# A change to a kernel

A Trainium2 kernel in raw Bass. Each change is traced through the code before it is run; then its result is given, and at the end why.

## The inputs

From the reference program:

~~~python
D_MODEL = 1024
BATCH = 1
SEQ = 256
DEPTH = 2
DEC_BATCH = 1
DEC_SEQ = 256
PAST_LEN = 128
SSD_EXPAND = 2
D_INNER = SSD_EXPAND * D_MODEL
SSD_HEAD_DIM = 64
SSD_HEADS = D_INNER // SSD_HEAD_DIM
SSD_GROUPS = 8
SSD_STATE = 128
SSD_CHUNK = 128
D_CONV = 5
GN = SSD_GROUPS * SSD_STATE
CONV_DIM = D_INNER + 2 * GN
ATTN_HEAD_DIM = 64
HEADS_PER_GROUP = 8
DILATION_GROUPS = ((128, 1), (512, 4), (2048, 16))
ATTN_HEADS = HEADS_PER_GROUP * len(DILATION_GROUPS)
ATTN_WIDTH = ATTN_HEADS * ATTN_HEAD_DIM
ATTN_OUT_WIDTH = HEADS_PER_GROUP * ATTN_HEAD_DIM
REL_BUCKETS = 32
REL_MAX_DISTANCE = 1024
PEER_HEADS = 8
PEER_N_KEYS = 128
PEER_EXPERTS = PEER_N_KEYS * PEER_N_KEYS
PEER_KEY_DIM = 256
PEER_HALF = PEER_KEY_DIM // 2
PEER_TOPK = 16
PEER_TOKEN_BLOCK = 128
RMS_EPS = 1e-6
OFF_XBC = D_INNER
OFF_DT = OFF_XBC + CONV_DIM
OFF_Q = OFF_DT + 2 * SSD_HEADS
OFF_K = OFF_Q + ATTN_WIDTH
OFF_V = OFF_K + ATTN_WIDTH
OFF_GATE = OFF_V + ATTN_WIDTH
_drawn_inputs = setup_inputs
def setup_inputs(seed: int = 0) -> dict:
    key = jax.random.key(seed)
    ks = jax.random.split(key, 24)
    f32 = jnp.float32
    nrm = lambda k, shape, scale: jax.random.normal(k, shape, f32) * scale
    dt0 = jnp.exp(jax.random.uniform(ks[7], (DEPTH, 2, SSD_HEADS), f32, np.log(1e-3), np.log(1e-1)))
    return {
        'x_prompt': nrm(ks[0], (BATCH, SEQ, D_MODEL), 1.0),
        'x_sample': nrm(ks[1], (DEC_BATCH, DEC_SEQ, D_MODEL), 1.0),
        'rel_bias': nrm(ks[2], (REL_BUCKETS, ATTN_HEADS), 0.5),
        'norm1_w': 1.0 + nrm(ks[3], (DEPTH, D_MODEL), 0.05),
        'w_in': nrm(ks[4], (DEPTH, D_MODEL, IN_COLS), D_MODEL ** -0.5),
        'conv_w': nrm(ks[5], (DEPTH, D_CONV, CONV_DIM), D_CONV ** -0.5),
        'conv_b': nrm(ks[6], (DEPTH, CONV_DIM), 0.01),
        'A_log': jnp.log(jax.random.uniform(ks[8], (DEPTH, 2, SSD_HEADS), f32, 1.0, 16.0)),
        'dt_bias': dt0 + jnp.log(-jnp.expm1(-dt0)),
        'D_skip': 1.0 + nrm(ks[9], (DEPTH, SSD_HEADS), 0.1),
        'ssd_norm_w': 1.0 + nrm(ks[10], (DEPTH, D_INNER), 0.05),
        'w_ssd_out': nrm(ks[11], (DEPTH, D_INNER, D_MODEL), D_INNER ** -0.5),
        'w_attn_out': nrm(ks[12], (DEPTH, ATTN_OUT_WIDTH, D_MODEL), ATTN_OUT_WIDTH ** -0.5),
        'w_out': nrm(ks[13], (DEPTH, D_MODEL, D_MODEL), D_MODEL ** -0.5),
        'norm2_w': 1.0 + nrm(ks[14], (DEPTH, D_MODEL), 0.05),
        'w_query': nrm(ks[15], (DEPTH, D_MODEL, PEER_HEADS * PEER_KEY_DIM), D_MODEL ** -0.5),
        'sub_keys': nrm(ks[16], (DEPTH, 2, PEER_N_KEYS, PEER_HALF), PEER_HALF ** -0.5),
        'expert_u': nrm(ks[17], (DEPTH, PEER_EXPERTS, D_MODEL), D_MODEL ** -0.5),
        'expert_v': nrm(ks[18], (DEPTH, PEER_EXPERTS, D_MODEL), PEER_HEADS ** -0.5),
        'final_norm_w': 1.0 + nrm(ks[19], (D_MODEL,), 0.05),
    }
def setup_inputs(seed=0):
    import zlib
    import numpy as np
    out = dict(_drawn_inputs(seed))
    spreads = {}
    factors = {}
    for name, (base, spread) in spreads.items():
        noise = np.random.default_rng([zlib.crc32(name.encode()), seed]).standard_normal(out[name].shape)
        drawn = base * np.exp(spread * noise) if base else spread * noise
        out[name] = __import__('jax').numpy.asarray(drawn.astype(out[name].dtype))
    for name, factor in factors.items():
        out[name] = (out[name] * factor).astype(out[name].dtype)
    return out
~~~

## The kernel

This version passes the check below. Parts that the changes do not touch are left out, as marked.

~~~python
from contextlib import ExitStack
import numpy as np
import concourse.bass as bass
from concourse import mybir
F32 = mybir.dt.float32
F32R = mybir.dt.float32r
BF16 = mybir.dt.bfloat16
U32 = mybir.dt.uint32
ALU = mybir.AluOpType
ACT = mybir.ActivationFunctionType
AX = mybir.AxisListType.X
P = 128
D = 1024
KD = D // P
SEQ = 256
NSEQ = 2
T = NSEQ * SEQ
NT = T // P
DEPTH = 2
D_INNER = 2048
GROUPS = 8
RH = 4
HD = 64
SSD_HEADS = 32
CONV = 5
CONV_DIM = D_INNER + 2 * GROUPS * P
ATTN_WIDTH = 1536
NG = 3
WINDOWS = ((128, 1), (512, 4), (2048, 16))
REL_BUCKETS = 32
REL_MAX = 1024
PH = 8
TOPK = 16
ROWS = 4
COLS = 4
CANDS = ROWS * TOPK + (TOPK - ROWS) * COLS
EXPERT_TILES = 128
EPS = 1e-6
OFF_XBC = D_INNER
OFF_DT = OFF_XBC + CONV_DIM
OFF_Q = OFF_DT + 2 * SSD_HEADS
OFF_K = OFF_Q + ATTN_WIDTH
OFF_V = OFF_K + ATTN_WIDTH
OFF_GATE = OFF_V + ATTN_WIDTH
NEG = -1e30
UNIT = KD * P
SLOTS = 7
CREDIT = 16
STRIPES = 8
BLOCKS = 4
PHASES = (("ssd", GROUPS, (0, 1, 2, 3, 4, 5)), ("att", 4, (0, 1, 2, 3, 4, 5, 6, 2, 3)), ("mrg", 8, (0, 1, 2, 3, 4)),
          ("out", 1, (0, 1, 2, 3, 4, 5, 6, 2)), ("qry", PH // 2, (0, 1, 2, 3, 4, 5)),
          ("pre", BLOCKS, (0, 1)), ("val", BLOCKS, (3, 4, 5, 6)), ("peer", (STRIPES - 1) * BLOCKS, (0, 1, 2, 0, 3, 4, 5, 6)))
NAMES = [q[0] for q in PHASES]
UNITS = sum(i * len(n) for _, i, n in PHASES)
BASE = {}
LOADS = {}
_u = 0
_per_slot = [0] * SLOTS
for _name, _i, _n in PHASES:
    BASE[_name] = _u
    LOADS[_name] = list(_per_slot)
# ... lines 63 to 65 left out
SLOT_LOADS = list(_per_slot)
def last_user(name, j):
    k = NAMES.index(name)
    slot = PHASES[k][2][j]
    for jj in range(j - 1, -1, -1):
        if PHASES[k][2][jj] == slot:
            return BASE[name] + jj
    for back in range(1, len(PHASES) + 1):
        pn, it, slots = PHASES[(k - back) % len(PHASES)]
        for jj in range(len(slots) - 1, -1, -1):
            if slots[jj] == slot:
                return BASE[pn] + (it - 1) * len(slots) + jj - (UNITS if k - back < 0 else 0)
    raise ValueError(name)
SPLIT = {}
# ... lines 80 to 83 left out
SPLITS = _u
SPLIT_PEER = (0, 1, 2, 4, 3, 5, 6, 7)
LOAD_PEER = (0, 1, 2, 4, 5, 3, 6, 7)
PW_N1, PW_N2, PW_CONV = 0, 8, 16
PW_DTB = PW_CONV + GROUPS * 32
PW_ALOG = PW_DTB + 64
PW_KEYS = PW_ALOG + 64
PW_WDT = PW_KEYS + 256
PW = PW_WDT + KD * 64
C_ID, C_LE, C_GE, C_ONE, C_MF, C_MB, C_I16, C_IOTA = 0, 128, 256, 384, 512, 768, 1024, 1040
CW = C_IOTA + 144
RW = 2 * SEQ
def t5_bucket(rel):
    half = REL_BUCKETS // 2
    exact = half // 2
    n = np.abs(rel)
    large = exact + (np.log(np.maximum(n, 1) / exact) / np.log(REL_MAX / exact) * (half - exact)).astype(np.int32)
    large = np.minimum(large, half - 1)
    return np.where(rel > 0, half, 0) + np.where(n < exact, n, large)
def constants():
    c = np.zeros((P, CW), np.float32)
    i = np.arange(P)
    c[:, C_ID:C_ID + P] = np.eye(P)
    c[:, C_LE:C_LE + P] = i[:, None] <= i[None, :]
    c[:, C_GE:C_GE + P] = i[:, None] >= i[None, :]
    c[:, C_ONE:C_ONE + P] = 1.0
    c[:, C_MF:C_MF + P] = np.where(i[None, :] >= i[:, None], 0.0, NEG)
    c[:, C_MB + P:C_MB + 2 * P] = np.where(i[None, :] <= i[:, None], 0.0, NEG)
    c[:, C_I16:C_I16 + 16] = np.arange(16)
    c[:, C_IOTA:C_IOTA + 144] = np.arange(144)
    return c
def bias_constants():
    d = np.arange(RW) - (SEQ - 1)
    hot = (t5_bucket(d)[None, :] == np.arange(REL_BUCKETS)[:, None]).astype(np.float32)
    mask = np.full((NG * 8, RW), NEG, np.float32)
    for g, (win, dil) in enumerate(WINDOWS):
        ok = (d % dil == 0) & (np.abs(d // dil) <= (win // 2) // dil)
        mask[g * 8:(g + 1) * 8, ok] = 0.0
    out = np.zeros((56, RW), np.float32)
    out[0:32] = hot
    out[32:56] = mask
    return out
class Count:
    def __init__(self, sem, per_layer, before=0):
        self.sem, self.per_layer, self.before = sem, per_layer, before
    def at(self, layer, n):
        return layer * self.per_layer + (n + self.before)
def spread(ap, axis, n):
    s = ap.unsqueeze(axis)
    shape = list(s.shape)
    shape[axis] = n
    return s.broadcast_to(shape)
def build(nc, x_prompt, x_sample, consts, biases, rel, par, w_ssd, w_att, w_mrg, w_out, w_qry, w_u, w_v,
          w_final, y_prompt, y_sample):
    with ExitStack() as ctx:
        at_byte = {}
        def sb(name, shape, dt=F32):
            t = ctx.enter_context(nc.sbuf_tensor(name, shape, dt))
            at_byte[name] = nc.sbuf_base - int(np.prod(shape[1:])) * (2 if dt is BF16 else 4)
            return t
        def part(name, ap):
            shape = list(ap.shape)
            return nc.alloc_sbuf_tensor_at(name, shape, F32R, offset=at_byte[ap.tensor.name] + 4 * ap.offset)
        def sem(name):
            return ctx.enter_context(nc.semaphore(name))
        def count(name, per_layer, before=0):
            return Count(sem(name), per_layer, before)
        a_dram = nc.dram_tensor("a_rows", [2, SSD_HEADS, T], F32).ap()
        r_dram = nc.dram_tensor("bias_rows", [NG * 8, RW], F32).ap()
        bias_dram = nc.dram_tensor("bias_tiles", [4, 2, P, 6, SEQ], F32).ap()
        bank = [ctx.enter_context(nc.psum_tensor(f"bank{i}", [P, 512], F32)) for i in range(4)]
        routes = ctx.enter_context(nc.psum_tensor("banks4to7", [P, 4, 512], F32))
        def pb(i):
            return bank[i][:, :] if i < 4 else routes[:, i - 4, :]
# ... lines 158 to 174 left out
        WORDS = 21300
# ... lines 176 to 211 left out
        E = cut(8, 768)
# ... lines 213 to 223 left out
        BM = cut(2, 6, SEQ)
# ... lines 225 to 256 left out
        CV = cut(NT, PH, TOPK)
        ID = [cut(NT, PH, TOPK) for _ in range(2)]
# ... lines 259 to 264 left out
        Gs = [yT, cut(16, T)]
        gh = [cut(T) for _ in range(4)]
        ghh = [cut(T) for _ in range(4)]
        hi_u = [spare[0][:, :], spare[1][:, :]]
        hi_v = [late[:, 0:UNIT], late[:, UNIT:2 * UNIT], pr[:, 0:UNIT], cut(UNIT)]
        hi_u = [part(f"hi_u{n}", a) for n, a in enumerate(hi_u)]
        hi_v = [part(f"hi_v{n}", a) for n, a in enumerate(hi_v)]
        lo = [part(f"lo{n}", ring[n][:, :]) for n in range(7)]
        y_hi, y_lo = part("y_hi", yh), part("y_lo", yT[:, :, :])
        m_hi, m_lo = part("m_hi", mTh), part("m_lo", mT)
        hT_hi, hT_lo = part("hT_hi", hTh), part("hT_lo", hT[:, :, :])
# ... lines 276 to 322 left out
        TK = 18
# ... lines 324 to 327 left out
        CH = STRIPES * BLOCKS * 8
        h_eq, h_ok, h_mm, G_ok = (count(n, CH) for n in ("h_eq", "h_ok", "h_mm", "G_ok"))
        h0_mm, hid_ok, gh0_m = count("h0_mm", 16), count("hid_ok", 16, 4), count("gh0_m", 16)
        u_mm, u_ge, gh_m = (count(n, EXPERT_TILES - 16, b) for n, b in (("u_mm", 0), ("u_ge", 2), ("gh_m", 0)))
        gh_hi, gh_ok = count("gh_hi", EXPERT_TILES), count("gh_ok", EXPERT_TILES)
        w_hi, w_lo = count("w_hi", SPLITS), count("w_lo", SPLITS)
        hh_ok, hl_ok = count("hh_ok", 16), count("hl_ok", 16)
        yh_ok, yl_ok, mh_ok, ml_ok = (count(n, k) for n, k in (("yh_ok", 16), ("yl_ok", 16), ("mh_ok", 8), ("ml_ok", 8)))
        v_mm, v_add = count("v_mm", 256), count("v_add", 256, 2)
        f_w, f_ss, f_v, f_sq, f_x, f_ok, f_out = (sem(n) for n in ("f_w", "f_ss", "f_v", "f_sq", "f_x", "f_ok", "f_out"))
        block = ctx.enter_context(nc.Block())
        def wait_alone(e, c, layer, n):
            value = c.at(layer, n)
            e.compute_val(value)
            e.wait_ge(cst_in, 16)
            e.wait_ge(c.sem, value)
        def h_piece(h, n):
            return h[:, 4 * (n % 2):4 * (n % 2) + 4, (n // 2) * P:(n // 2 + 1) * P]
        def loaded(e, l, name, i, j):
            slots = PHASES[NAMES.index(name)][2]
            s = slots[j]
            first, each = LOADS[name][s], slots.count(s)
            e.wait_ge(w_in[s], (l * SLOT_LOADS[s] + i * each + (first + slots[:j].count(s) + 1)) * 16)
        def split_no(name, i, j):
            slots = PHASES[NAMES.index(name)][2]
            if name == "peer":
                j = SPLIT_PEER.index(j)
            return i * (4 if name == "mrg" else len(slots)) + (SPLIT[name] + j)
        def places(name, j):
            slot = PHASES[NAMES.index(name)][2][j]
            return slot, hi_v[slot - 3] if name == "val" or (name == "peer" and j >= 4) else hi_u[j % 2]
        @block.sync
        def _(sp):
            sp.dma_start(cst[:, :], consts).then_inc(cst_in, 16)
            sp.dma_start(x[:, 0:2, :], x_prompt.rearrange("b (t p) d -> p (b t) d", p=P)).then_inc(x_in, 16)
            sp.dma_start(x[:, 2:4, :], x_sample.rearrange("b (t p) d -> p (b t) d", p=P)).then_inc(x_in, 16)
            def load(src, j, free_at):
                sp.compute_val(src.offset)
                if free_at is not None:
                    sp.compute_val(free_at)
                    sp.wait_ge(cst_in, 16)
                    sp.wait_ge(slot_free.sem, free_at)
                sp.dma_start(ring[j][:, :], src).then_inc(w_in[j], 16)
            def phase(l, name, unit, order=None):
                _, iters, slots = PHASES[NAMES.index(name)]
                n = len(slots)
                order = order or range(n)
                for j in order:
                    u = last_user(name, j)
                    load(unit(0, j), slots[j], slot_free.at(l, u + 1) if u >= -CREDIT else None)
                if iters > 1:
                    with sp.Fori(1, iters) as i:
                        for j in order:
                            earlier = [jj for jj in range(j) if slots[jj] == slots[j]]
                            if earlier:
                                u = i * n + (BASE[name] + earlier[-1])
                            else:
                                last = max(jj for jj in range(n) if slots[jj] == slots[j])
                                u = (i - 1) * n + (BASE[name] + last)
                            load(unit(i, j), slots[j], slot_free.at(l, u + 1))
            with sp.Fori(0, DEPTH) as l:
                phase(l, "ssd", lambda i, j: w_ssd[l, i, j])
                phase(l, "att", lambda i, j: w_att[l, i, j])
                phase(l, "mrg", lambda i, j: w_mrg[l, i, j])
                phase(l, "out", lambda i, j: w_out[l, j])
                tiles = w_u.rearrange("l b j p u -> l (b j) p u")
                phase(l, "qry", lambda i, j: tiles[l, i * 2 + j // 3] if j % 3 == 2 else w_qry[l, i, j // 3 * 2 + j % 3])
                phase(l, "pre", lambda i, j: tiles[l, i * 2 + (8 + j)])
                phase(l, "val", lambda i, j: w_v[l, i, j])
                phase(l, "peer", lambda i, j: w_u[l, i + BLOCKS, j] if j < 4 else w_v[l, i + BLOCKS, j - 4], LOAD_PEER)
            yp = y_prompt.rearrange("b (t p) d -> p (b t) d", p=P)
            ys = y_sample.rearrange("b (t p) d -> p (b t) d", p=P)
            for tt in range(NT):
                sp.wait_ge(f_ok, tt + 1)
                dst = yp[:, tt, :] if tt < 2 else ys[:, tt - 2, :]
                sp.dma_start(dst, fin[tt % 2]).then_inc(f_out, 16)
                sp.wait_ge(f_out, 16 * (tt + 1))
        @block.gpsimd
        def _(pool):
# ... lines 407 to 418 left out
            with pool.Fori(0, DEPTH) as l:
# ... lines 420 to 422 left out
                def spread_rows(g):
                    return (aBC, spread(a_dram[:, bass.ds(g * RH, RH), :].rearrange("d h t -> d (h t)"), 0, P))
                def low(name, i, j):
                    slot, hi = places(name, j)
                    pool.wait_ge(w_hi.sem, w_hi.at(l, split_no(name, i, j) + 1))
                    nc.gpsimd.tensor_tensor(lo[slot][:, :], ring[slot][:, :], hi[:, :], ALU.subtract).then_inc(w_lo.sem, 1)
                dst, src = spread_rows(0)
                wait_alone(pool, aT_out, l, 16)
                pool.dma_start(dst.rearrange("p d h t -> p d (h t)"), src).then_inc(bc_in.sem, 16)
                def add_squares(g):
                    for i in range(2):
                        pool.wait_ge(sq_ok.sem, sq_ok.at(l, g * 2 + (i + 1)))
                        pool.wait_ge(sq_sum.sem, sq_sum.at(l, g * 2 + (i + 1)))
                        nc.gpsimd.tensor_tensor(sqsum, sqsum, sq[i], ALU.add).then_inc(sq_sum.sem, 1)
                low("ssd", 0, 0)
                low("ssd", 0, 1)
                def group(g, more):
                    for j in range(2, 6):
                        low("ssd", g, j)
                    if more:
                        dst, src = spread_rows(g + 1)
                        pool.compute_val(src.offset)
                        wait_alone(pool, arg, l, g * 8 + 8)
                        pool.dma_start(dst.rearrange("p d h t -> p d (h t)"), src).then_inc(bc_in.sem, 16)
                    low("ssd", g + 1, 0)
                    low("ssd", g + 1, 1)
                    add_squares(g)
# ... lines 450 to 452 left out
                def bias_tiles(hp):
                    return BM.rearrange("p q h k -> p q (h k)"), bias_dram[hp].rearrange("q p h k -> p q (h k)")
# ... lines 455 to 457 left out
                def pair(hp, more):
                    for j in range(2, 9):
                        low("att", hp, j)
                    low("att", hp + 1, 0)
                    low("att", hp + 1, 1)
                    if more:
                        dst, src = bias_tiles(hp + 1)
                        pool.compute_val(src.offset)
                        wait_alone(pool, s_v, l, hp * 8 + 8)
                        pool.dma_start(dst, src).then_inc(bm_in.sem, 16)
# ... lines 468 to 474 left out
                    low("mrg", c + 1, 1)
                for j in range(2, 8):
                    low("out", 0, j)
                with pool.Fori(0, PH // 2) as h2:
                    for n in range(6):
                        low("qry", h2, n)
                with pool.Fori(0, BLOCKS) as b:
                    for n in range(2):
                        low("pre", b, n)
                with pool.Fori(0, BLOCKS) as b:
                    for n in range(4):
                        low("val", b, n)
                with pool.Fori(0, (STRIPES - 1) * BLOCKS) as blk:
                    for n in SPLIT_PEER:
                        low("peer", blk, n)
                src = par[l + 1]
                pool.compute_val(src.offset)
                wait_alone(pool, v_mm, l, 256)
                pool.dma_start(pr[:, :], src).then_inc(par_in.sem, 16)
            pool.wait_ge(par_in.sem, 16 * (DEPTH + 1))
            pool.wait_ge(v_add.sem, v_add.at(DEPTH, 0))
            pool.dma_start(wfin, w_final.partition_broadcast(P)).then_inc(f_w, 16)
            pool.wait_ge(f_w, 16)
        @block.tensor
        def _(pe):
            pe.sem_inc(slot_free.sem, CREDIT - 1)
            pe.wait_ge(cst_in, 16)
            pe.wait_ge(rel_in, 48)
            pe.matmul(pb(0)[0:NG * 8, :], rel_w[0:REL_BUCKETS], hot_rel[0:REL_BUCKETS], start=True, stop=True).then_inc(rel_mm, 1)
            def project(l, name, i, j, out, rhs, n=KD):
                loaded(pe, l, name, i, j)
                for k in range(n):
                    mm = pe.matmul(out, ring[j][:, k * P:(k + 1) * P], rhs[:, k, :], start=k == 0, stop=k == n - 1)
                    if k == 0:
                        mm.then_inc(slot_free.sem, 1)
                return mm
            def product3(out, a, b, start, stop):
                return [pe.matmul(out, a[p], b[q], start=start and n == 0, stop=stop and n == 2)
                        for n, (p, q) in enumerate(((0, 0), (0, 1), (1, 0)))]
            def project3(l, name, i, j, out, high=hT_hi, low=hT_lo, start=True, stop=True, k0=0):
                slot, hi = places(name, j)
                pe.wait_ge(w_lo.sem, w_lo.at(l, split_no(name, i, j) + 1))
                for k in range(KD):
                    cols = slice(k * P, (k + 1) * P)
                    mm = product3(out, (hi[:, cols], lo[slot][:, cols]), (high[:, k0 + k, :], low[:, k0 + k, :]),
                                  start and k == 0, stop and k == KD - 1)
                    if k == 0:
                        mm[0].then_inc(slot_free.sem, 1)
                return mm[-1]
            def norm(l, w):
                for tt in range(NT):
                    pe.wait_ge(n_xn.sem, n_xn.at(l, 4 * w + tt + 1))
                    if tt >= 2:
                        pe.wait_ge(hT_ok.sem, hT_ok.at(l, 8 * w + 2 * (tt - 1)))
                    for half in range(2):
                        out = pb(2 * (tt % 2) + half)
                        for k in range(4):
                            kk = 4 * half + k
                            mm = pe.transpose(out[:, k * P:(k + 1) * P], xn[tt % 2][:, kk * P:(kk + 1) * P], ident)
                        mm.then_inc(n_tr.sem, 1)
            with pe.Fori(0, DEPTH) as l:
# ... lines 536 to 558 left out
                with pe.Fori(0, GROUPS) as g:
                    for j in range(4):
                        if j == 2:
                            pe.wait_ge(y_v.sem, y_v.at(l, g * 2))
                        project3(l, "ssd", g, j, pb(j)).then_inc(c_mm.sem, 1)
                    for i in range(2):
                        pe.wait_ge(z_s.sem, z_s.at(l, g * 2 + i - 1))
                        project3(l, "ssd", g, 4 + i, pb(4 + i)).then_inc(z_mm.sem, 1)
                    for s in range(NSEQ):
                        pe.wait_ge(c_s.sem, c_s.at(l, g * 4 + 2))
# ... lines 569 to 593 left out
                pe.wait_ge(z_s.sem, z_s.at(l, 2 * GROUPS))
                pe.matmul(pb(4), ones, sqsum, start=True, stop=True).then_inc(r_mm.sem, 1)
                wait_alone(pe, y_v, l, 2 * GROUPS)
                wait_alone(pe, r_ok, l, 1)
                with pe.Fori(0, 4) as hp:
                    pe.wait_ge(o_ok.sem, o_ok.at(l, hp))
                    for u in range(9):
                        if u >= 4:
                            if u % 2 == 0:
                                pe.wait_ge(p_evA.sem, p_evA.at(l, hp * 5 + (u - 4) // 2 + 1))
                            else:
                                pe.wait_ge(p_evV.sem, p_evV.at(l, hp * 4 + (u - 4) // 2 + 1))
                        project3(l, "att", hp, u, pb(u % 4)).then_inc(p_mm.sem, 1)
                    pe.wait_ge(p_evA.sem, p_evA.at(l, hp * 5 + 5))
                    pe.wait_ge(p_evV.sem, p_evV.at(l, hp * 4 + 4))
# ... lines 609 to 622 left out
                    pe.wait_ge(vt_ok.sem, vt_ok.at(l, hp * 3 + 3))
                    def values(js):
                        j, s = js // 2, js % 2
                        pe.wait_ge(t_evA.sem, t_evA.at(l, hp * 6 + (3 * js + 4) // 2))
                        pe.wait_ge(t_evV.sem, t_evV.at(l, hp * 6 + (3 * js + 3) // 2))
                        for q in range(6):
                            g, kt = q // 2, q % 2
                            mm = pe.matmul(pb(0)[64 * j:64 * j + 64, s * SEQ:(s + 1) * SEQ],
                                           vtok[g][:, 2 * s + kt, 64 * j:64 * j + 64],
                                           PTt[js % 2][:, q * SEQ:(q + 1) * SEQ], start=(q == 0), stop=(q == 5))
                        mm.then_inc(o_mm.sem, 1)
# ... lines 634 to 653 left out
                with pe.Fori(0, 4) as c2:
                    for h in range(2):
                        c, b = c2 * 2 + h, 4 * h
                        pe.wait_ge(mT_ok.sem, mT_ok.at(l, c - 1))
                        project3(l, "mrg", c, 0, pb(b)).then_inc(ga_mm.sem, 1)
                        project3(l, "mrg", c, 1, pb(b + 1)).then_inc(gb_mm.sem, 1)
                        pe.wait_ge(yl_ok.sem, yl_ok.at(l, 8))
                        project3(l, "mrg", c, 2, pb(b + 2), y_hi, y_lo, stop=False)
                        pe.wait_ge(yl_ok.sem, yl_ok.at(l, 16))
                        project3(l, "mrg", c, 3, pb(b + 2), y_hi, y_lo, start=False, k0=8).then_inc(pa_mm.sem, 1)
                        project(l, "mrg", c, 4, pb(b + 3), oT, n=4).then_inc(pb_mm.sem, 1)
                for k in range(KD):
                    pe.wait_ge(ml_ok.sem, ml_ok.at(l, k + 1))
                    pe.wait_ge(w_lo.sem, w_lo.at(l, split_no("out", 0, k) + 1))
                    slot, hi = places("out", k)
                    for n in range(8):
# ... lines 670 to 679 left out
                with pe.Fori(0, PH // 2) as h2:
                    for hh in range(2):
                        for s in range(2):
                            if s == 0:
                                pe.wait_ge(hid_ok.sem, hid_ok.at(l, h2 * 2 + hh - 1))
                            project3(l, "qry", h2, 3 * hh + s, pb(2 * hh + s)).then_inc(q_mm.sem, 1)
                        pe.wait_ge(q_sv.sem, q_sv.at(l, h2 * 4 + 2 * hh - 2))
                        for s in range(2):
# ... lines 688 to 692 left out
                            mm.then_inc(q_s.sem, 1)
                        project3(l, "qry", h2, 3 * hh + 2, pb(2 * hh)).then_inc(h0_mm.sem, 1)
                pe.wait_ge(hid_ok.sem, hid_ok.at(l, 8))
                pe.wait_ge(g_ok.sem, g_ok.at(l, 1))
# ... lines 697 to 700 left out
                wait_alone(pe, gt_ok, l, 7)
                def outer(l, base, c):
                    pe.wait_ge(h_ok.sem, h_ok.at(l, base + (c + 1)))
                    for t in range(16):
                        mm = pe.matmul(routes[:, 2 * (c % 2) + t // 8, 64 * (t % 8):64 * (t % 8) + 48],
                                       Bh[c % 2][:, :, t], A3[c % 2][:, :, :, t], start=True, stop=True)
                    mm.then_inc(h_mm.sem, 1)
                with pe.Fori(0, BLOCKS) as b:
                    for c in range(8):
                        outer(l, b * 8, c)
                        if c % 4 == 1:
                            n = c // 4
                            pe.wait_ge(hid_ok.sem, hid_ok.at(l, b * 2 + (7 + n)))
                            project3(l, "pre", b, n, pb(n)).then_inc(h0_mm.sem, 1)
                def values(n, j):
                    tt, nh = n // 2, n % 2
                    tok, cols = slice(tt * P, (tt + 1) * P), slice(nh * 512, (nh + 1) * 512)
                    return product3(pb(2 + n % 2), (gh_h[j][:, tok], gh_l[j][:, tok]),
                                    (hi_v[j][:, cols], lo[3 + j][:, cols]), j == 0, j == 3)
                def block_values(name, i, j0, blk, after):
                    for n in range(2):
                        pe.wait_ge(v_add.sem, v_add.at(l, blk * 8 + n - 1))
                        for j in range(3):
                            if n == 0:
                                pe.wait_ge(w_lo.sem, w_lo.at(l, split_no(name, i, j0 + j) + 1))
                                pe.wait_ge(gh_ok.sem, gh_ok.at(l, blk * 4 + (j + 1)))
                            mm = values(n, j)
                            if n == 0 and j == 0:
                                mm[0].then_inc(slot_free.sem, 1)
                    pe.wait_ge(w_lo.sem, w_lo.at(l, split_no(name, i, j0 + 3) + 1))
                    pe.wait_ge(gh_ok.sem, gh_ok.at(l, blk * 4 + 4))
                    for n in range(8):
                        if n < 2:
                            mm = values(n, 3)
                        else:
                            pe.wait_ge(v_add.sem, v_add.at(l, blk * 8 + n - 1))
                            for j in range(4):
                                mm = values(n, j)
                                if n == 7 and j < 3:
                                    mm[-1].then_inc(slot_free.sem, 1)
                        mm[-1].then_inc(v_mm.sem, 1)
                        after(n)
                with pe.Fori(0, BLOCKS) as b:
                    block_values("val", b, 0, b, lambda n: outer(l, b * 8 + BLOCKS * 8, n))
                def block(blk, more):
                    base = blk * 8 + BLOCKS * 8
                    i = blk - BLOCKS
                    for j in range(4):
                        pe.wait_ge(u_ge.sem, u_ge.at(l, i * 4 + j - 1))
                        project3(l, "peer", i, j, pb(j % 2)).then_inc(u_mm.sem, 1)
                        if more:
                            outer(l, base, j)
                    block_values("peer", i, 4, blk, lambda n: outer(l, base, 4 + n // 2) if more and n % 2 else None)
# ... lines 754 to 758 left out
        def _(act):
# ... lines 760 to 763 left out
            def norm(l, w):
                if w == 0:
                    act.wait_ge(v_add.sem, v_add.at(l, 0))
                else:
                    act.wait_ge(x_mid.sem, x_mid.at(l, 8))
# ... lines 769 to 774 left out
                for n in range(8):
                    act.wait_ge(hT_ok.sem, hT_ok.at(l, 8 * w + (n + 1)))
                    act.activation(h_piece(hT_hi, n), h_piece(hT, n), ACT.Copy).then_inc(hh_ok.sem, 1)
            act.wait_ge(x_in, 32)
            with act.Fori(0, DEPTH) as l:
                def high(name, i, j):
                    slot, hi = places(name, j)
                    loaded(act, l, name, i, j)
                    act.activation(hi[:, :], ring[slot][:, :], ACT.Copy).then_inc(w_hi.sem, 1)
                norm(l, 0)
                high("ssd", 0, 0)
# ... lines 786 to 793 left out
                    def decay(n):
                        act.wait_ge(arg.sem, arg.at(l, g * 8 + (n + 1)))
                        act.activation(E[:, n, :], E[:, n, :], ACT.Exp).then_inc(ex.sem, 1)
                    def centre(j):
                        act.wait_ge(c_mm.sem, c_mm.at(l, g * 4 + (j + 1)))
                        act.activation(cx[j], pb(j), ACT.Identity, bias=gp[:, 8 * j + 5:8 * j + 6],
                                       scale=gp[:, 8 * j + 2:8 * j + 3]).then_inc(c_acc.sem, 1)
                    def silu(j):
                        act.wait_ge(c_ok.sem, c_ok.at(l, g * 4 + (j + 1)))
                        act.activation(cx[j], cx[j], ACT.Silu).then_inc(c_s.sem, 1)
                    def silu_z(i):
                        act.wait_ge(z_mm.sem, z_mm.at(l, g * 2 + (i + 1)))
                        act.activation(zs[i], pb(4 + i), ACT.Silu).then_inc(z_s.sem, 1)
# ... lines 807 to 840 left out
                with act.Fori(0, 4) as hp:
                    for u in range(9):
                        act.wait_ge(p_mm.sem, p_mm.at(l, hp * 9 + (u + 1)))
                        if u % 2 == 0:
                            dst = qk[u] if u < 6 else vraw[u - 6]
                            act.activation(dst, pb(u % 4), ACT.Copy, scale=HD ** -0.5 if u < 6 else 1.0).then_inc(p_evA.sem, 1)
                        if u < 7:
                            high("att", hp, u + 2)
# ... lines 849 to 892 left out
                with act.Fori(0, PH // 2) as h2:
                    def high_q(n):
                        high("qry", h2, n)
                    def query(n):
                        act.wait_ge(q_mm.sem, q_mm.at(l, h2 * 4 + (n + 1)))
                        act.activation(qT[n], pb(n), ACT.Copy).then_inc(q_ev.sem, 1)
                    def hid(n):
                        act.wait_ge(h0_mm.sem, h0_mm.at(l, h2 * 2 + (n + 1)))
                        act.activation(yT[:, h2 * 2 + n, :], pb(2 * n), ACT.Gelu).then_inc(hid_ok.sem, 1)
                    def scores(hh):
                        act.wait_ge(k_done.sem, k_done.at(l, h2 * 2 + hh - 1))
                        for s in range(2):
                            act.wait_ge(q_s.sem, q_s.at(l, h2 * 4 + (2 * hh + s + 1)))
                            act.activation(sc[hh][:, s], pb(4 + 2 * hh + s).rearrange("p (t n) -> p t n", t=NT),
                                           ACT.Copy).then_inc(q_sv.sem, 1)
# ... lines 908 to 921 left out
                act.wait_ge(g_v.sem, g_v.at(l, 1))
                act.activation(Ge, Ge, ACT.Exp).then_inc(g_e.sem, 1)
                act.wait_ge(gt_mm.sem, gt_mm.at(l, 3))
                with act.Fori(0, BLOCKS) as b:
                    high("pre", b, 0)
                    high("pre", b, 1)
                    for n in range(2):
                        act.wait_ge(h0_mm.sem, h0_mm.at(l, b * 2 + (9 + n)))
                        act.activation(yT[:, b * 2 + (8 + n), :], pb(n), ACT.Gelu).then_inc(hid_ok.sem, 1)
                with act.Fori(0, BLOCKS) as b:
                    act.wait_ge(v_add.sem, v_add.at(l, b * 8))
                    for j in range(4):
                        act.wait_ge(gh0_m.sem, gh0_m.at(l, b * 4 + (j + 1)))
                        act.activation(gh_h[j][:, :], Gs[1][:, b * 4 + j, :], ACT.Copy).then_inc(gh_hi.sem, 1)
                    for j in range(4):
                        high("val", b, j)
                with act.Fori(0, (STRIPES - 1) * BLOCKS) as blk:
                    def high_p(n):
                        high("peer", blk, n)
                    def gelu(j):
                        act.wait_ge(u_mm.sem, u_mm.at(l, blk * 4 + (j + 1)))
                        act.activation(gh[j], pb(j % 2), ACT.Gelu).then_inc(u_ge.sem, 1)
                    def routed_high(j):
                        act.wait_ge(gh_m.sem, gh_m.at(l, blk * 4 + (j + 1)))
                        act.activation(gh_h[j][:, :], gh[j], ACT.Copy).then_inc(gh_hi.sem, 1)
# ... lines 947 to 961 left out
                    routed_high(3)
            act.wait_ge(v_add.sem, v_add.at(DEPTH, 0))
            for tt in range(NT):
                if tt:
# ... lines 966 to 970 left out
        def _(v):
# ... lines 972 to 988 left out
            v.wait_ge(x_in, 32)
            v.memset(stat[:, 60:61], 0.0).then_inc(v_add.sem, 2)
            def norm(l, w):
                v.wait_ge(n_ss.sem, n_ss.at(l, 4 * w + 4))
# ... lines 993 to 997 left out
                def scale(tt):
                    if tt >= 2:
                        v.wait_ge(n_tr.sem, n_tr.at(l, 8 * w + 2 * (tt - 1)))
                    v.tensor_scalar(xn[tt % 2], x[:, tt, :], stat[:, 12 + tt:13 + tt], None, ALU.mult).then_inc(n_xn.sem, 1)
                def store(tt):
                    for half in range(2):
                        v.wait_ge(n_tr.sem, n_tr.at(l, 8 * w + 2 * tt + half + 1))
                        o = (PW_N1, PW_N2)[w] + 4 * half
                        v.tensor_tensor(hT[:, 4 * half:4 * half + 4, tt * P:(tt + 1) * P],
                                        pb(2 * (tt % 2) + half).rearrange("p (k t) -> p k t", k=4),
                                        spread(pr[:, o:o + 4], 2, P), ALU.mult).then_inc(hT_ok.sem, 1)
# ... lines 1009 to 1016 left out
            def low_h(l, w):
                for n in range(8):
                    v.wait_ge(hh_ok.sem, hh_ok.at(l, 8 * w + n + 1))
                    v.tensor_tensor(h_piece(hT_lo, n), h_piece(hT, n), h_piece(hT_hi, n), ALU.subtract).then_inc(hl_ok.sem, 1)
            with v.Fori(0, DEPTH) as l:
                norm(l, 0)
# ... lines 1023 to 1025 left out
                def link(ins):
                    step[0] += 1
                    ins.then_inc(dt_v.sem, 1)
                    v.wait_ge(dt_v.sem, dt_v.at(l, step[0]))
# ... lines 1030 to 1125 left out
                    def link(ins):
                        st[0] += 1
                        ins.then_inc(a_v.sem, 1)
                        v.wait_ge(a_v.sem, a_v.at(l, hp * 6 + st[0]))
# ... lines 1130 to 1174 left out
                with v.Fori(0, PH // 2) as h2:
                    for hh in range(2):
                        h = h2 * 2 + hh
                        st = [0]
                        def link(ins):
                            st[0] += 1
                            ins.then_inc(k_v.sem, 1)
                            wait_alone(v, k_v, l, h * TK + st[0])
                        def top16(src, tmp, val, idx, n):
                            for i in range(n):
                                ins = v.max(val(i)[:, 0:8], src(i))
# ... lines 1186 to 1255 left out
                wait_alone(v, gt_ok, l, 7)
                def one_hots(l, base, stripe, tok, c):
                    n0 = base + (c + 1)
                    o = tok + 16 * c
                    v.tensor_tensor(eq[c % 2], spread(idT[0][:, bass.ds(o, 16)], 1, 16),
                                    iota_b[:, bass.ds(stripe * 16, 16), :], ALU.is_equal).then_inc(h_eq.sem, 1)
                    v.tensor_tensor(Bh[c % 2], spread(idT[1][:, bass.ds(o, 16)], 1, P), iota_b[:, 0:P, :], ALU.is_equal)
                    v.wait_ge(h_eq.sem, h_eq.at(l, n0))
                    v.tensor_tensor(A3[c % 2], spread(eq[c % 2], 1, 3), spread(gP[:, :, bass.ds(o, 16)], 2, 16),
                                    ALU.mult).then_inc(h_ok.sem, 1)
                def collect(l, base, G, tok, c):
                    v.wait_ge(h_mm.sem, h_mm.at(l, base + (c + 1)))
                    src = routes[:, 2 * (c % 2):2 * (c % 2) + 2, :].rearrange("p a (t x) -> p (a t) x", x=64)
                    src = src[:, :, 0:48].rearrange("p t (q n) -> p n t q", q=3)
                    v.tensor_reduce(G[:, :, bass.ds(tok + 16 * c, 16)], src, AX, ALU.add).then_inc(G_ok.sem, 1)
                with v.Fori(0, BLOCKS) as b:
                    for c in range(0, 8, 2):
                        one_hots(l, b * 8, 0, b * P, c)
                        one_hots(l, b * 8, 0, b * P, c + 1)
                        collect(l, b * 8, Gs[1], b * P, c)
                        collect(l, b * 8, Gs[1], b * P, c + 1)
                v.wait_ge(hid_ok.sem, hid_ok.at(l, 16))
                v.wait_ge(G_ok.sem, G_ok.at(l, 8 * BLOCKS))
                for t in range(16):
                    v.tensor_tensor(Gs[1][:, t, :], Gs[1][:, t, :], yT[:, t, :], ALU.mult).then_inc(gh0_m.sem, 1)
                def add_values(blk, n):
                    xo = x[:, n // 2, n % 2 * 512:(n % 2 + 1) * 512]
                    v.wait_ge(v_mm.sem, v_mm.at(l, blk * 8 + (n + 1)))
                    v.tensor_tensor(xo, xo, pb(2 + n % 2), ALU.add).then_inc(v_add.sem, 1)
                wait_alone(v, gh0_m, l, 16)
                with v.Fori(0, BLOCKS) as b:
                    base = b * 8 + BLOCKS * 8
                    one_hots(l, base, 1, b * P, 0)
                    for j in range(4):
                        v.wait_ge(gh_hi.sem, gh_hi.at(l, b * 4 + (j + 1)))
                        v.tensor_tensor(gh_l[j][:, :], Gs[1][:, b * 4 + j, :], gh_h[j][:, :], ALU.subtract).then_inc(gh_ok.sem, 1)
                    for n in range(8):
                        if n:
# ... lines 1294 to 1297 left out
                def block(stripe, b, G, G_next):
                    blk = stripe * BLOCKS + b
                    base = blk * 8 + BLOCKS * 8
                    i = (stripe - 1) * BLOCKS + b
                    def routed(j):
                        v.wait_ge(u_ge.sem, u_ge.at(l, i * 4 + (j + 1)))
                        v.wait_ge(G_ok.sem, G_ok.at(l, stripe * (8 * BLOCKS) + 8 * BLOCKS))
                        v.tensor_tensor(gh[j], gh[j], G[:, b * 4 + j, :], ALU.mult).then_inc(gh_m.sem, 1)
                    def routed_low(j):
                        v.wait_ge(gh_hi.sem, gh_hi.at(l, blk * 4 + (j + 1)))
                        v.tensor_tensor(gh_l[j][:, :], gh[j], gh_h[j][:, :], ALU.subtract).then_inc(gh_ok.sem, 1)
                    for j in range(4):
                        if G_next is not None:
                            one_hots(l, base, stripe + 1, b * P, j)
                            if j:
                                collect(l, base, G_next, b * P, j - 1)
                        routed(j)
                        if j:
                            routed_low(j - 1)
                    routed_low(3)
                    for n in range(8):
                        if n % 2 == 0 and G_next is not None:
                            collect(l, base, G_next, b * P, 3 + n // 2)
                            one_hots(l, base, stripe + 1, b * P, 4 + n // 2)
                        add_values(blk, n)
                    if G_next is not None:
                        collect(l, base, G_next, b * P, 7)
# ... lines 1325 to 1336 left out
            for tt in range(NT):
                if tt >= 2:
                    v.wait_ge(f_out, 16 * (tt - 1))
                v.scalar_tensor_tensor(out=fin[tt % 2], in0=x[:, tt, :], scalar=stat[:, 12 + tt:13 + tt], in1=wfin,
                                       op0=ALU.mult, op1=ALU.mult).then_inc(f_ok, 1)
def unit_tiles(w, cols):
    k = w.shape[0] // P
    r = w.reshape(k, P, -1)
    return np.stack([np.ascontiguousarray(r[:, :, c:c + P].transpose(1, 0, 2)).reshape(P, k * P) for c in cols])
# ... lines 1346 to 1351 left out
        cols = [[OFF_XBC + D_INNER + g * P, OFF_XBC + D_INNER + (GROUPS + g) * P, OFF_XBC + 2 * g * P,
                 OFF_XBC + (2 * g + 1) * P, 2 * g * P, (2 * g + 1) * P] for g in r]
        w_ssd.append(np.stack([unit_tiles(w, c) for c in cols]))
        cols = [[o + g * 512 + hp * P for g in range(NG) for o in (OFF_Q, OFF_K)]
                + [OFF_V + g * 512 + hp * P for g in range(NG)] for hp in range(4)]
# ... lines 1357 to 1392 left out
def kernel(**inputs):
# ... lines 1394 to 1398 left out
    for name, a in lay_out({k: _np.asarray(v) for k, v in inputs.items()}).items():
        a = _np.ascontiguousarray(a)
        arrays[f"in_{name}"] = a
        args[name] = nc.dram_tensor(f"in_{name}", a.shape, F32, kind="ExternalInput").ap()
    for name in ("y_prompt", "y_sample"):
        args[name] = nc.dram_tensor(f"out_{name}", (1, SEQ, D), F32, kind="ExternalOutput").ap()
# ... lines 1405 to 1408 left out
~~~

## The check

Each version is built for the chip and then run in the instruction-level simulator with its race detector on. The run must end, and the outputs must be finite and agree with the reference within bounds. A version can fail by a data race, a semaphore race, a deadlock, NaN or inf, wrong values, a read of memory that it has not written, or a refusal by the build. The simulator fills memory that was never written with NaN and refuses most reads of bytes that still belong to an earlier tile.

## Change 1, to the kernel above

~~~diff
--- before.py
+++ after.py
@@ -50,7 +50,7 @@
 BLOCKS = 4
 PHASES = (("ssd", GROUPS, (0, 1, 2, 3, 4, 5)), ("att", 4, (0, 1, 2, 3, 4, 5, 6, 2, 3)), ("mrg", 8, (0, 1, 2, 3, 4)),
           ("out", 1, (0, 1, 2, 3, 4, 5, 6, 2)), ("qry", PH // 2, (0, 1, 2, 3, 4, 5)),
-          ("pre", BLOCKS, (0, 1)), ("val", BLOCKS, (3, 4, 5, 6)), ("peer", (STRIPES - 1) * BLOCKS, (0, 1, 2, 0, 3, 4, 5, 6)))
+          ("pre", BLOCKS, (0, 1)), ("val", BLOCKS // 2, (3, 4, 5, 6, 0, 1, 2, 6)), ("peer", (STRIPES - 1) * BLOCKS, (0, 1, 2, 0, 3, 4, 5, 6)))
 NAMES = [q[0] for q in PHASES]
 UNITS = sum(i * len(n) for _, i, n in PHASES)
 BASE = {}
@@ -355,7 +355,9 @@
             return i * (4 if name == "mrg" else len(slots)) + (SPLIT[name] + j)
         def places(name, j):
             slot = PHASES[NAMES.index(name)][2][j]
-            return slot, hi_v[slot - 3] if name == "val" or (name == "peer" and j >= 4) else hi_u[j % 2]
+            if name == "val":
+                return slot, (hi_v[2], hi_v[3], hi_v[0], hi_v[1], hi_u[0], hi_u[1], hi_v[0], hi_v[1])[j]
+            return slot, hi_v[j - 4] if name == "peer" and j >= 4 else hi_u[j % 2]
         @block.sync
         def _(sp):
             sp.dma_start(cst[:, :], consts).then_inc(cst_in, 16)
@@ -393,7 +395,7 @@
                 tiles = w_u.rearrange("l b j p u -> l (b j) p u")
                 phase(l, "qry", lambda i, j: tiles[l, i * 2 + j // 3] if j % 3 == 2 else w_qry[l, i, j // 3 * 2 + j % 3])
                 phase(l, "pre", lambda i, j: tiles[l, i * 2 + (8 + j)])
-                phase(l, "val", lambda i, j: w_v[l, i, j])
+                phase(l, "val", lambda i, j: w_v[l, i * 2 + j // 4, j % 4])
                 phase(l, "peer", lambda i, j: w_u[l, i + BLOCKS, j] if j < 4 else w_v[l, i + BLOCKS, j - 4], LOAD_PEER)
             yp = y_prompt.rearrange("b (t p) d -> p (b t) d", p=P)
             ys = y_sample.rearrange("b (t p) d -> p (b t) d", p=P)
@@ -481,9 +483,9 @@
                 with pool.Fori(0, BLOCKS) as b:
                     for n in range(2):
                         low("pre", b, n)
-                with pool.Fori(0, BLOCKS) as b:
-                    for n in range(4):
-                        low("val", b, n)
+                with pool.Fori(0, BLOCKS // 2) as b2:
+                    for n in range(8):
+                        low("val", b2, n)
                 with pool.Fori(0, (STRIPES - 1) * BLOCKS) as blk:
                     for n in SPLIT_PEER:
                         low("peer", blk, n)
@@ -511,10 +513,11 @@
             def product3(out, a, b, start, stop):
                 return [pe.matmul(out, a[p], b[q], start=start and n == 0, stop=stop and n == 2)
                         for n, (p, q) in enumerate(((0, 0), (0, 1), (1, 0)))]
-            def project3(l, name, i, j, out, high=hT_hi, low=hT_lo, start=True, stop=True, k0=0):
+            def project3(l, name, i, j, out, high=hT_hi, low=hT_lo, start=True, stop=True, k0=0, ks=range(KD)):
                 slot, hi = places(name, j)
-                pe.wait_ge(w_lo.sem, w_lo.at(l, split_no(name, i, j) + 1))
-                for k in range(KD):
+                if ks[0] == 0:
+                    pe.wait_ge(w_lo.sem, w_lo.at(l, split_no(name, i, j) + 1))
+                for k in ks:
                     cols = slice(k * P, (k + 1) * P)
                     mm = product3(out, (hi[:, cols], lo[slot][:, cols]), (high[:, k0 + k, :], low[:, k0 + k, :]),
                                   start and k == 0, stop and k == KD - 1)
@@ -708,15 +711,18 @@
                 with pe.Fori(0, BLOCKS) as b:
                     for c in range(8):
                         outer(l, b * 8, c)
-                        if c % 4 == 1:
-                            n = c // 4
+                        n = c // 4
+                        if c % 4 == 0:
                             pe.wait_ge(hid_ok.sem, hid_ok.at(l, b * 2 + (7 + n)))
-                            project3(l, "pre", b, n, pb(n)).then_inc(h0_mm.sem, 1)
-                def values(n, j):
+                        mm = project3(l, "pre", b, n, pb(n), ks=range(c % 4 * 2, c % 4 * 2 + 2))
+                        if c % 4 == 3:
+                            mm.then_inc(h0_mm.sem, 1)
+                def values(n, j, name, j0):
+                    slot, hi = places(name, j0 + j)
                     tt, nh = n // 2, n % 2
                     tok, cols = slice(tt * P, (tt + 1) * P), slice(nh * 512, (nh + 1) * 512)
                     return product3(pb(2 + n % 2), (gh_h[j][:, tok], gh_l[j][:, tok]),
-                                    (hi_v[j][:, cols], lo[3 + j][:, cols]), j == 0, j == 3)
+                                    (hi[:, cols], lo[slot][:, cols]), j == 0, j == 3)
                 def block_values(name, i, j0, blk, after):
                     for n in range(2):
                         pe.wait_ge(v_add.sem, v_add.at(l, blk * 8 + n - 1))
@@ -724,24 +730,26 @@
                             if n == 0:
                                 pe.wait_ge(w_lo.sem, w_lo.at(l, split_no(name, i, j0 + j) + 1))
                                 pe.wait_ge(gh_ok.sem, gh_ok.at(l, blk * 4 + (j + 1)))
-                            mm = values(n, j)
+                            mm = values(n, j, name, j0)
                             if n == 0 and j == 0:
                                 mm[0].then_inc(slot_free.sem, 1)
                     pe.wait_ge(w_lo.sem, w_lo.at(l, split_no(name, i, j0 + 3) + 1))
                     pe.wait_ge(gh_ok.sem, gh_ok.at(l, blk * 4 + 4))
                     for n in range(8):
                         if n < 2:
-                            mm = values(n, 3)
+                            mm = values(n, 3, name, j0)
                         else:
                             pe.wait_ge(v_add.sem, v_add.at(l, blk * 8 + n - 1))
                             for j in range(4):
-                                mm = values(n, j)
+                                mm = values(n, j, name, j0)
                                 if n == 7 and j < 3:
                                     mm[-1].then_inc(slot_free.sem, 1)
                         mm[-1].then_inc(v_mm.sem, 1)
                         after(n)
-                with pe.Fori(0, BLOCKS) as b:
-                    block_values("val", b, 0, b, lambda n: outer(l, b * 8 + BLOCKS * 8, n))
+                with pe.Fori(0, BLOCKS // 2) as b2:
+                    for odd in range(2):
+                        b = b2 * 2 + odd
+                        block_values("val", b2, 4 * odd, b, lambda n: outer(l, b * 8 + BLOCKS * 8, n))
                 def block(blk, more):
                     base = blk * 8 + BLOCKS * 8
                     i = blk - BLOCKS
@@ -928,13 +936,19 @@
                     for n in range(2):
                         act.wait_ge(h0_mm.sem, h0_mm.at(l, b * 2 + (9 + n)))
                         act.activation(yT[:, b * 2 + (8 + n), :], pb(n), ACT.Gelu).then_inc(hid_ok.sem, 1)
-                with act.Fori(0, BLOCKS) as b:
+                high("val", 0, 0)
+                high("val", 0, 1)
+                for b in range(BLOCKS):
                     act.wait_ge(v_add.sem, v_add.at(l, b * 8))
                     for j in range(4):
                         act.wait_ge(gh0_m.sem, gh0_m.at(l, b * 4 + (j + 1)))
                         act.activation(gh_h[j][:, :], Gs[1][:, b * 4 + j, :], ACT.Copy).then_inc(gh_hi.sem, 1)
-                    for j in range(4):
-                        high("val", b, j)
+                    for j in range(2, 4):
+                        high("val", b // 2, b % 2 * 4 + j)
+                    if b < BLOCKS - 1:
+                        for j in range(2):
+                            high("val", (b + 1) // 2, (b + 1) % 2 * 4 + j)
+                wait_alone(act, v_add, l, BLOCKS * 8)
                 with act.Fori(0, (STRIPES - 1) * BLOCKS) as blk:
                     def high_p(n):
                         high("peer", blk, n)
@@ -1269,11 +1283,11 @@
                     src = src[:, :, 0:48].rearrange("p t (q n) -> p n t q", q=3)
                     v.tensor_reduce(G[:, :, bass.ds(tok + 16 * c, 16)], src, AX, ALU.add).then_inc(G_ok.sem, 1)
                 with v.Fori(0, BLOCKS) as b:
-                    for c in range(0, 8, 2):
+                    one_hots(l, b * 8, 0, b * P, 0)
+                    for c in range(1, 8):
                         one_hots(l, b * 8, 0, b * P, c)
-                        one_hots(l, b * 8, 0, b * P, c + 1)
-                        collect(l, b * 8, Gs[1], b * P, c)
-                        collect(l, b * 8, Gs[1], b * P, c + 1)
+                        collect(l, b * 8, Gs[1], b * P, c - 1)
+                    collect(l, b * 8, Gs[1], b * P, 7)
                 v.wait_ge(hid_ok.sem, hid_ok.at(l, 16))
                 v.wait_ge(G_ok.sem, G_ok.at(l, 8 * BLOCKS))
                 for t in range(16):
~~~

### Trace

1. The diff, hunk by hunk.
 - `PHASES`: `val` becomes `BLOCKS // 2` = 2 trips over slots (3,4,5,6,0,1,2,6). This touches `ring`, `w_in`, `slot_free`, `w_hi`, `w_lo`.
 - `places`: new high-half table for `val`; `peer` uses `hi_v[j - 4]`.
 - SP: source of `val` is `w_v[l, i * 2 + j // 4, j % 4]`.
 - Pool: 2 trips of 8 `low`.
 - PE: `project3` gains `ks`; `pre` is spread over four `outer` calls (banks 0, 1 beside 4 to 7); `values` gets its operands from `places`; `val` runs as 2 × 2.
 - ACT: two `val` highs move ahead of the gate waits, later ones are prefetched, and `wait_alone(act, v_add, l, BLOCKS * 8)` is added.
 - DVE: the order of `one_hots` and `collect` in the first stripe changes.

2. Totals. `val` had 4 × 4 = 16 units and has 2 × 8 = 16, so `UNITS`, `BASE["peer"]` and the 16 splits agree. `split_no` gives i*8 + j, so 0..15. The per-slot totals come from lines 63 to 65, left out; `SPLIT` is filled in lines 80 to 83, also left out. `loaded` uses `slots.count(s)`: slot 6 has each = 2, targets first+1, first+2, then first+3, first+4, in SP's load order.

3. Sources. Unit (0,5) reads `w_v[l, 1, 1]`, (1,0) reads `w_v[l, 2, 0]`, (1,7) reads `w_v[l, 3, 3]`. PE's block is b = b2*2 + odd with j0 = 4*odd, so block 3 uses (1,4..7). They match. The index form `i * 2 + ...` already stands in `tiles[l, i * 2 + (8 + j)]`.

4. Slot release. Let val units be numbered 0..15. Does every load wait for the right user? A unit u's release is the increment that brings `slot_free` to `slot_free.at(l, u + 1)`. In `block_values`, the first matmul of j = 0 increments once (releasing the previous unit), then at n = 7 the last matmuls of j = 0, 1, 2 increment. Unit 3 is thus released by the first matmul of unit 4. The Trainium skill's TensorE page has MATMULs start and complete in program order, so that increment covers earlier matmuls.
 Loads on the first trip: slots 3, 4, 5 last belong to `qry`; slot 6 to `out`; slot 0 and 1 to `pre` trip 3; slot 2 to `qry` j = 2. For unit 7 (slot 6) `last_user` gives unit 3, so it waits for unit 3. Second trip: j = 0 has `last` = 0, unit 0; j = 3 has `last` = 7, so unit 11 waits for unit 7, released by unit 8's first matmul; j = 7 waits for unit 11. For `peer`, `last_user` gives slot 0 → unit 12, slot 1 → 13, slot 2 → 14, slot 6 → 15. All consistent.

5. Is there a cycle? SP queue: loads 4, 5, 6 precede load 7, which waits for block 1's first matmul. That matmul needs `w_lo` of unit 4 and `gh_ok` of block 1. ACT's b = 0 pass issues highs 2, 3, 4, 5. Pass b = 1 waits `v_add` for 8, copies all four `gh_h`, then does highs 6, 7. So unit 4 and the gates are ready without high 7. Load 8 queues behind load 7, and high 8 follows high 7. Load 11 waits for block 2's start, which needs high 8 and `gh_h` of b = 2, both before high 11. The last pass, b = 3, does highs 14, 15 without prefetch; load 15 waits for unit 12's start, unit 12 being high-split in pass 2. No cycle.

6. Split order. ACT issues 0,1 | 2,3,4,5 | 6,7,8,9 | 10,11,12,13 | 14,15. Pool lows run 0..15 and PE waits in the same sequence, so each `w_hi` and `w_lo` count names the intended unit.

7. High buffers. Block 0 and 2 use hi_v 2, 3, 0, 1; block 1 and 3 use hi_u 0, 1, hi_v 0, 1. Prefetch in pass b = 0 writes hi_u 0, 1 while block 0 reads hi_v only. hi_u's last readers, `pre` trip 3, are covered by `h0_mm.at(l, b * 2 + (9 + n))` up to 16. Pass b = 1 writes hi_v 0, 1 after `v_add` 8 (block 0 finished), then hi_v 2, 3 for block 2, last read by block 0. Pass b = 2 writes hi_v 0, 1 after `v_add` 16, then hi_u for block 3, last read by block 1. Pool's reads of a high half precede PE's through `w_lo`. All ordered.

8. The early writes: does `high("val", 0, 0)` overwrite live bytes? It writes hi_v[2], which is `pr[:, 0:UNIT]`, and the next writes hi_v[3], a `cut`. ACT is then past `h0_mm` = 16, and PE issued those projections after `wait_alone(pe, gt_ok, l, 7)`. So the query scores reading the keys, and the routing work through the transposes, are done. Later data (`Gs`, `eq`, `Bh`, `A3`, `idT`, `gP`) already lives beside hi_v while `val` blocks run one-hots, so it cannot share those bytes. The next load into `pr` waits `v_mm` 256.

9. Peer handover. hi_u is now read by block 3, and `high_p` rewrites hi_u[0]. The added wait is for 32 additions beyond the base (`before` = 2 matches the `then_inc(v_add.sem, 2)` memset). DVE's 32nd addition follows PE's last `val` product, so hi_u and hi_v are free. DVE needs nothing further from ACT for those additions, so the wait ends. `peer` j = 4..7 gave hi_v[slot − 3] = 0..3; j − 4 gives the same.

10. `pre` in pieces. For c = 0: `outer`, wait, k = 0, 1; c = 1: k = 2, 3; c = 2: 4, 5; c = 3: 6, 7, then `h0_mm`. Start occurs at k = 0 only and stop at k = 7. Banks 0 and 1 hold these groups while `outer` writes `routes`, banks 4 to 7. By the PSUM page of the Trainium skill, `first_mm` clears only the bank it writes, so the open sum survives. The `hid_ok` wait moves to c % 4 == 0, ahead of the first write; value 2b + 7 + n still covers the Gelu read of the previous trip. `slot_free` rises once, at k = 0, and the following unit starts only after all eight k of this one.

11. One-hot order. Now: hots 0, hots 1, collect 0, hots 2, collect 1, ..., hots 7, collect 6, collect 7. `outer(2)` overwrites banks 4, 5 after `h_ok` of hots 2, issued behind collect 0 on DVE's strict FIFO. Hots 2 rewrites `Bh[0]` and `A3[0]` after collect 0 waited for `h_mm` 1. The middle trip c = 5 and trip c = 7 hold alike; the next b's hots 0 follows collect 7, which has waited for all eight products. PE's pieces between outers wait only on ACT and Pool, never on a later DVE step, so `collect` makes progress.

12. `values` with `places`: block 1, j = 3 gives slot 6, hi_v[1]; block 2, j = 0 gives slot 3, hi_v[2]. These are the halves ACT and Pool wrote. Operand types and shapes are unchanged, and no SBUF tensor is added.

13. Weighing. No fault was met. The riskiest new access is the prefetch into hi_u and its reuse by `peer`; `wait_alone(act, v_add, l, BLOCKS * 8)` closes it. Residual risk lies in the unseen `peer` tail of ACT and the cut layout. The forecast is a pass.

Verdict before the run: it passes the check (chance of passing: 87 in 100).

### Result

The version passed the check.

## Why change 1 passed

A near version deadlocked:

~~~text
DeadlockException: Deadlock detected!
simulate(): machine quiescent with 17 timeline(s) still parked — deadlock:
  Core 0: PE waits for DVE, DVE waits for ACT, ACT waits for SP, SP waits for PE.
  The program has branches, so an instruction said to be still to come may never run.
  Core 0: PE is stuck at I-4115 (Matmult, kernel.py:51
~~~

From that version to this one:

~~~diff
--- before.py
+++ after.py
@@ -941,9 +941,9 @@
                 for b in range(BLOCKS):
                     act.wait_ge(v_add.sem, v_add.at(l, b * 8))
-                    for j in range(2, 4):
-                        high("val", b // 2, b % 2 * 4 + j)
                     for j in range(4):
                         act.wait_ge(gh0_m.sem, gh0_m.at(l, b * 4 + (j + 1)))
                         act.activation(gh_h[j][:, :], Gs[1][:, b * 4 + j, :], ACT.Copy).then_inc(gh_hi.sem, 1)
+                    for j in range(2, 4):
+                        high("val", b // 2, b % 2 * 4 + j)
                     if b < BLOCKS - 1:
                         for j in range(2):
~~~

The tightest place is slot 6, which `val` now uses twice a trip: `(3, 4, 5, 6, 0, 1, 2, 6)`. Unit 7's load waits for the release of unit 3. `block_values` counts three releases at n = 7 for j < 3, so the fourth, unit 3's, comes only with the first matmul of unit 4, the start of block 1. That matmul waits for `gh_ok` of block 1. DVE raises it only after ACT's `gh_hi` copy for b = 1.

In the passing version ACT issues the four copies before `high("val", b // 2, b % 2 * 4 + j)`. So block 1 can start, unit 3 is released, unit 7 loads, and ACT's wait for it, which now stands behind the copies, can end. The same order serves units 11 and 15.

The near version put the two highs before the copies. At b = 1 ACT then waits in `loaded` for unit 7, with the copies behind it. The message gives the same ring: PE waits for DVE (`gh_ok`), DVE for ACT (`gh_hi`), ACT for SP (the load), SP for PE (`slot_free`). That I-4115 is block 1's first product is likely; the message does not name the semaphore. The rule comes from the code: an in-order stream must not wait for a load whose release depends on its own later instruction.

The trace in hindsight. The forecast was right. Step 5 decided it: unit 4 and the gates of block 1 are ready without high 7, since the copies come first. Step 4 supplied the release of unit 3 by unit 4's first matmul. Step 13 ranked the `hi_u` reuse as riskiest, while the near version broke at the order that step 5 had closed. Step 2 left the `SPLIT` and load tables to unseen lines, and step 8 relied partly on the unseen layout around `hi_v[3]`. The simulator's pass settles both doubts for this run, but nothing about a chip (not run).

To carry over. When a ring slot is used twice in one trip, find the instruction that releases its first use, and check that the engine preparing the second use issues everything that release depends on before it waits for the second load.
